# A change to a kernel

A Trainium2 kernel in Tile for eight cores. Each change is traced through the code before it is run; then its result is given, and at the end why.

## The inputs

From the reference program:

~~~python
D_MODEL = 1024
BATCH = 1
SEQ = 256
DEPTH = 2
HEAD_DIM = 64
N_MIXERS = 4
N_HEADS = D_MODEL // (N_MIXERS * HEAD_DIM)
W_A = N_HEADS * HEAD_DIM
W_B = N_HEADS * HEAD_DIM
W_C = N_HEADS * HEAD_DIM
W_D = N_HEADS * HEAD_DIM
D_MIX = W_A + W_B + W_C + W_D
IN_COLS = 3 * W_A + 2 * W_B + 3 * W_C + 3 * W_D
MOBA_BLOCK = 256
MOBA_TOPK = 3
MOBA_Q_CHUNK = 32
SGU_CHUNK = 128
CONV_WIDTH = 3
DILATED_PATTERNS = ((128, 1), (512, 4), (2048, 16))
D_FF = 2816
N_EXPERTS = 8
TOP_K = 2
MOE_BLOCK = 256
N_DENSE = (DEPTH + 1) // 2
N_MOE = DEPTH // 2
RMS_EPS = 1e-6
LN_EPS = 1e-5
ATTN_SCALE = HEAD_DIM ** -0.5
kernel_name = 'hybrid_moba_sgu_conv_dilated_moe_block'
_drawn_inputs = setup_float32
def setup_float32(seed: int = 0) -> dict:
    key = jax.random.key(0)
    ks = jax.random.split(key, 18)
    def nrm(k, shape, scale):
        return jax.random.normal(k, shape, jnp.float32) * scale
    return {
        'x': nrm(ks[0], (BATCH, SEQ, D_MODEL), 1.0),
        'g_mix': 1.0 + nrm(ks[1], (DEPTH, D_MODEL), 0.02),
        'w_in': nrm(ks[2], (DEPTH, D_MODEL, IN_COLS), D_MODEL ** -0.5),
        'sgu_ln_g': 1.0 + nrm(ks[3], (DEPTH, W_B), 0.02),
        'sgu_w': nrm(ks[4], (DEPTH, N_HEADS, SGU_CHUNK, SGU_CHUNK), SGU_CHUNK ** -0.5),
        'sgu_b': nrm(ks[5], (DEPTH, N_HEADS, SGU_CHUNK), 0.02),
        'conv_w': nrm(ks[6], (DEPTH, CONV_WIDTH, W_C), CONV_WIDTH ** -0.5),
        'w_out': nrm(ks[7], (DEPTH, D_MIX, D_MODEL), D_MIX ** -0.5),
        'g_ffn': 1.0 + nrm(ks[8], (DEPTH, D_MODEL), 0.02),
        'dense_w_gate': nrm(ks[9], (N_DENSE, D_MODEL, D_FF), D_MODEL ** -0.5),
        'dense_w_up': nrm(ks[10], (N_DENSE, D_MODEL, D_FF), D_MODEL ** -0.5),
        'dense_w_down': nrm(ks[11], (N_DENSE, D_FF, D_MODEL), D_FF ** -0.5),
        'router_w': nrm(ks[12], (N_MOE, D_MODEL, N_EXPERTS), D_MODEL ** -0.5),
        'moe_w_gate': nrm(ks[13], (N_MOE, N_EXPERTS, D_MODEL, D_FF), D_MODEL ** -0.5),
        'moe_w_up': nrm(ks[14], (N_MOE, N_EXPERTS, D_MODEL, D_FF), D_MODEL ** -0.5),
        'moe_w_down': nrm(ks[15], (N_MOE, N_EXPERTS, D_FF, D_MODEL), D_FF ** -0.5),
        'g_final': 1.0 + nrm(ks[16], (D_MODEL,), 0.02),
    }
def setup_float32(seed=0):
    import zlib
    import numpy as np
    out = dict(_drawn_inputs(seed))
    spreads = {}
    factors = {'sgu_ln_g': 3.694, 'sgu_b': 3.52, 'g_final': 2.862}
    for name, (base, spread) in spreads.items():
        noise = np.random.default_rng([zlib.crc32(name.encode()), seed]).standard_normal(out[name].shape)
        drawn = base * np.exp(spread * noise) if base else spread * noise
        out[name] = __import__('jax').numpy.asarray(drawn.astype(out[name].dtype))
    for name, factor in factors.items():
        out[name] = (out[name] * factor).astype(out[name].dtype)
    return out
def setup_inputs():
    return {k: jnp.asarray(v).astype(jnp.bfloat16) for k, v in setup_float32(0).items()}
~~~

## The kernel

This version passes the check below. Lines that stand in the diff are not repeated here, as marked.

~~~python
import numpy as np
import concourse.bass as bass
from concourse import mybir
BF = mybir.dt.bfloat16
F32 = mybir.dt.float32
I32 = mybir.dt.int32
ACTF = mybir.ActivationFunctionType
ALU = mybir.AluOpType
AX = mybir.AxisListType
ALL = ("core_a", "core_b", "hbm")
CAP = 96
NEG = -1.0e30
def input_shard_spec():
    return {
        "conv_w": (None, None, ALL),
        "sgu_ln_g": (None, ALL),
        "w_out": (None, None, ALL),
        "dense_w_gate": (None, None, ALL),
        "dense_w_up": (None, None, ALL),
        "dense_w_down": (None, None, ALL),
        "moe_w_gate": (None, ALL, None, None),
        "moe_w_up": (None, ALL, None, None),
        "moe_w_down": (None, ALL, None, None),
    }
def _tables():
    i = np.arange(256)[:, None]
    j = np.arange(256)[None, :]
    d = i - j
    causal = d >= 0
    cnt_d = (causal & (d <= 128)).astype(int) + (causal & (d % 4 == 0)) + (causal & (d % 16 == 0))
    per_core = np.zeros((8, 128, 384 + 8 + 1), np.float32)
    for c in range(8):
        cnt = causal.astype(int) if c < 4 else cnt_d
        b = np.where(cnt > 0, np.log(np.maximum(cnt, 1)), NEG).astype(np.float32)
# ... lines 35 to 55 stand in the diff
    with tc.sbuf_pool(name="sb", bufs=1) as sb, tc.psum_pool(name="ps", bufs=1) as ps, \
            tc.sbuf_pool(name="wk", bufs=1) as wk:
# ... lines 58 to 131 stand in the diff
        mgs = ins["moe_w_gate"][0, 0].rearrange("(t p) f -> p t f", p=128)
# ... lines 133 to 176 stand in the diff
        rxy = sb.tile([128, 2, 8, 256], BF, name="rxy", tag="m3")
        ry = [rxy[:, 0], recv_tile([128, 8, 256], BF, "ry1")[:]]
        rx = [rxy[:, 1], recv_tile([128, 8, 256], BF, "rx1")[:]]
        rss = [recv_tile([128, 8, 2], F32, f"rss{n}") for n in range(2)]
        ract = sb.tile([128, 3, 8, 256], BF, name="ract", tag="m0")
        rxt = recv_tile([128, 8, 2, 128], BF, "rxt")
        rlg = recv_tile([128, 8, 18], F32, "rlg")
        rfs = recv_tile([128, 8, 2], F32, "rfs")
        bufs = [*rst, rxy, ry[1], rx[1], *rss, ract, rxt, rlg, rfs]
        rmo, rfin = ry[1], rxt
        NS = 2 + 2 + 2 + 2 + 3 + 2 + 1 + 2
        with tc.collective(replica_groups=GROUP, shared_outs=[b[:] for b in bufs], sems=NS) as cc:
            sems = list(cc.sems)
            def gather(dst, src):
                s = sems.pop(0)
                inc = cc.remote_dma_broadcast_einops(dst, src, remote_sem=s, repeat="R p f -> S p R f")
                cc.wait_inc(s, inc, acquire=[dst])
            def rstd_from(ss, name):
                r = wk.tile([128, 2], F32, name=name)
                V.tensor_scalar(r[:], ss, 1e-6, None, ALU.add)
                G.tensor_tensor(r[:], r[:], negh[:], ALU.pow)
                return r
            def bcast(r, name):
                dg = wk.tile([128, 2, 128], F32, name="dg")
                pb = ps.tile([128, 256], F32, name="pb", tag="pb")
                for t in range(2):
                    V.tensor_scalar(dg[:, t, :], identf, r[:, t:t + 1], None, ALU.mult)
                    T.matmul(pb[:, t * 128:(t + 1) * 128], onesf, dg[:, t, :], start=True, stop=True)
                rb = wk.tile([128, 256], F32, name="rbc")
                S.copy(rb[:], pb[:])
                return rb
            def send_x(n, psum, resid_in, gcol, resid_out):
                rg = wk.tile([128, 256], F32, name="rg", tag="rg")
                V.tensor_scalar(rg[:], resid_in[:], gslf[:, gcol:gcol + 1], None, ALU.mult)
                xg = wk.tile([128, 256], BF, name="xg")
                V.scalar_tensor_tensor(xg[:], psum[:], gslf[:, gcol:gcol + 1], rg[:], ALU.mult, ALU.add)
                gather(rx[n], xg[:])
                V.tensor_tensor(resid_out[:], psum[:], resid_in[:], ALU.add)
                sq = wk.tile([128, 256], BF, name="sq")
                V.tensor_tensor(sq[:], resid_out[:], resid_out[:], ALU.mult)
                pss = ps.tile([128, 2], F32, name="pss", tag="pb")
                for t in range(2):
                    T.matmul(pss[:, t:t + 1], sq[:, t * 128:(t + 1) * 128], onesb[:, 0:1], start=True, stop=True)
                ss = wk.tile([128, 2], F32, name="ss")
                S.mul(ss[:], pss[:], 1.0 / 1024.0)
                gather(rss[n][:], ss[:])
            def recv_rstd(n):
# ... lines 224 to 233 stand in the diff
                px = ps.tile([128, 256], BF, name="px", tag=f"p{k % 2}")
# ... lines 235 to 273 stand in the diff
                T.matmul(psc[:, 128:384], qT[:, 128:256], kT[:, :], start=True, stop=True)
                sc = wk.tile([128, 384], F32, name="sc", tag="u4")
                nm = wk.tile([128, 2], F32, name="nm")
                pr = wk.tile([128, 384], BF, name="pr")
                zz = wk.tile([128, 2], F32, name="zz")
                dz = wk.tile([128, 2, 128], BF, name="dz")
                rz = wk.tile([128, 2], F32, name="rz")
                for t, (a, b) in enumerate([(0, 128), (128, 384)]):
                    V.tensor_tensor_reduce(sc[:, a:b], psc[:, a:b], bias[:, a:b], -1.0, 3.0e38, ALU.add, ALU.min,
                                           nm[:, t:t + 1])
                    S.activation(pr[:, a:b], sc[:, a:b], ACTF.Exp, scale=-1.0, bias=nm[:, t:t + 1],
                                 accum_out=zz[:, t:t + 1])
                    V.reciprocal(rz[:, t:t + 1], zz[:, t:t + 1])
                    V.tensor_scalar(dz[:, t, :], ident[:], rz[:, t:t + 1], None, ALU.mult)
                ppt = ps.tile([128, 384], F32, name="ppt", tag="p6")
                T.matmul(ppt[:, 0:128], pr[:, 0:128], dz[:, 0, :], start=True, stop=True)
                T.matmul(ppt[:, 128:256], pr[:, 128:256], dz[:, 1, :], start=True, stop=True)
                T.matmul(ppt[:, 256:384], pr[:, 256:384], dz[:, 1, :], start=True, stop=True)
                pT = wk.tile([128, 384], BF, name="pT")
                S.copy(pT[:], ppt[:])
                po = ps.tile([64, 256], F32, name="po", tag="p0")
# ... lines 295 to 319 stand in the diff
                for t in range(2):
                    V.tensor_scalar(vn[:, t, :], vB[:, t, :], mean[:, t:t + 1], var[:, t:t + 1], ALU.subtract, ALU.mult)
                psv = ps.tile([128, 256], F32, name="psv", tag="p1")
                for t in range(2):
# ... lines 324 to 339 stand in the diff
                m = 128 if j < 2 else 96
                pgu = ps.tile([128, 2, 256], F32, name="pgu", tag=f"p{3 + j}")
                for n, w in enumerate((wg, wu)):
                    for k in range(8):
                        lw = w[:, k, j:256:2] if j < 2 else w[:, k, 256:352]
                        T.matmul(pgu[0:m, n, :], lw, rx[0][:, k, :], start=k == 0, stop=k == 7)
                gs = wk.tile([128, 2, 256], F32, name="gs", tag="u1")
                V.tensor_tensor(gs[0:m], pgu[0:m], rb1[0:m].unsqueeze(1).broadcast_to([m, 2, 256]), ALU.mult)
                sl = wk.tile([128, 256], F32, name="sl", tag="u3", bufs=2)
                S.activation(sl[0:m], gs[0:m, 0, :], ACTF.Silu)
                at = wk.tile([128, 256], BF, name="at", bufs=2)
                V.tensor_tensor(at[0:m], sl[0:m], gs[0:m, 1, :], ALU.mult)
                gather(ract[0:m, j, :, :], at[0:m, :])
            px2 = ps.tile([128, 256], F32, name="px2", tag="p2")
            n = 0
            for j in range(3):
                m = 128 if j < 2 else 96
                for R in range(8):
# ... lines 358 to 371 stand in the diff
                    T.matmul(px3[:, t, :], ry[1][:, R, t * 128:(t + 1) * 128], wo[1][:, R, :], start=R == 0, stop=R == 7)
            px3T = ps.tile([128, 256], F32, name="px3T", tag="p3")
            for R in range(8):
                T.matmul(px3T[:], wo[1][:, R, :], ry[1][:, R, :], start=R == 0, stop=R == 7)
            x3 = sb.tile([128, 2, 128], F32, name="x3")
            V.tensor_tensor(x3[:], px3[:], res2t[:], ALU.add)
            xg3 = sb.tile([128, 2, 128], BF, name="xg3")
            gbc = gbf[:, 0, :].unsqueeze(1).broadcast_to([128, 2, 128])
            V.tensor_tensor(xg3[:], x3[:], gbc, ALU.mult)
            gather(rxt[:].rearrange("p R t c -> p R (t c)"), xg3[:].rearrange("p t c -> p (t c)"))
            lgs = wk.tile([128, 18], F32, name="lgs")
            jk3 = wk.tile([128, 128], F32, name="jk3")
            for t in range(2):
                S.activation(jk3[:], x3[:, t, :], ACTF.Square, scale=1.0 / 32.0, accum_out=lgs[:, 16 + t:17 + t])
            x3g = wk.tile([128, 256], F32, name="x3g", tag="rg")
            V.tensor_tensor(x3g[:], px3T[:], resid2[:], ALU.add)
            V.tensor_scalar(x3g[:], x3g[:], gslf[:, 3:4], None, ALU.mult)
            plg = ps.tile([128, 16], F32, name="plg", tag="pb")
            for t in range(2):
                T.matmul(plg[:, t * 8:(t + 1) * 8], x3g[:, t * 128:(t + 1) * 128], rtrf[:], start=True, stop=True)
            V.tensor_copy(lgs[:, 0:16], plg[:])
            gather(rlg[:], lgs[:])
            lsum = wk.tile([128, 18], F32, name="lsum")
            V.tensor_reduce(lsum[:], rlg[:].rearrange("p R t -> p t R"), axis=AX.X, op=ALU.add)
            rstd3 = rstd_from(lsum[:, 16:18], "rstd3")
            h3 = sb.tile([128, 8, 2, 128], BF, name="h3", tag="A")
            for t in range(2):
                S.activation(h3[:, :, t, :], rxt[:, :, t, :], ACTF.Copy, scale=rstd3[:, t:t + 1])
            lg = wk.tile([128, 2, 8], F32, name="lg")
            m8 = wk.tile([128, 2, 8], F32, name="m8")
            own = wk.tile([128, 2], F32, name="own")
            dd = wk.tile([128, 2, 2], F32, name="dd")
            sel = wk.tile([128, 2], F32, name="sel")
            selb = wk.tile([128, 2], BF, name="selb")
            jk8 = wk.tile([128, 8], F32, name="jk8")
            for t in range(2):
                V.tensor_scalar(lg[:, t, :], lsum[:, t * 8:(t + 1) * 8], rstd3[:, t:t + 1], None, ALU.mult)
                V.max(m8[:, t, :], lg[:, t, :])
                V.tensor_tensor_reduce(jk8[:], lg[:, t, :], emask, 1.0, 0.0, ALU.mult, ALU.add, own[:, t:t + 1])
                V.tensor_scalar(dd[:, t, 0:1], own[:, t:t + 1], m8[:, t, 0:1], None, ALU.subtract)
                V.tensor_scalar(dd[:, t, 1:2], m8[:, t, 1:2], m8[:, t, 0:1], None, ALU.subtract)
                V.tensor_scalar(sel[:, t:t + 1], own[:, t:t + 1], m8[:, t, 1:2], None, ALU.is_ge)
            V.tensor_copy(selb[:], sel[:])
            ee = wk.tile([128, 2, 2], F32, name="ee")
            S.activation(ee[:], dd[:], ACTF.Exp)
            gate = wk.tile([128, 2], F32, name="gate")
            V.tensor_scalar(gate[:], ee[:, :, 1], 1.0, None, ALU.add)
            V.reciprocal(gate[:], gate[:])
            V.tensor_tensor(gate[:], gate[:], ee[:, :, 0], ALU.mult)
            prk = ps.tile([128, 4], F32, name="prk", tag="pb")
            T.matmul(prk[:, 0:1], tri[:], selb[:, 0:1], start=True, stop=True)
            T.matmul(prk[:, 1:2], tri[:], selb[:, 1:2], start=True, stop=False)
            T.matmul(prk[:, 1:2], onesb[:], selb[:, 0:1], start=False, stop=True)
            T.matmul(prk[:, 2:3], onesb[:], selb[:, 0:1], start=True, stop=False)
            T.matmul(prk[:, 2:3], onesb[:], selb[:, 1:2], start=False, stop=True)
            rank = wk.tile([128, 2], F32, name="rank")
            V.tensor_copy(rank[:], prk[:, 0:2])
            cnt_i = wk.tile([128, 1], I32, name="cnt_i")
            V.tensor_copy(cnt_i[:], prk[:, 2:3])
            part = sb.tile([128, 8, 2, 128], BF, name="part", tag="B")
            def expert_pass(i):
                P = wk.tile([128, 2, CAP], BF, name="P")
                PG = wk.tile([128, 2, CAP], BF, name="PG")
                for t in range(2):
                    V.tensor_scalar(P[:, t, :], iot[:, i * CAP:(i + 1) * CAP], rank[:, t:t + 1], sel[:, t:t + 1],
                                    ALU.is_equal, ALU.mult)
                    V.tensor_scalar(PG[:, t, :], P[:, t, :], gate[:, t:t + 1], None, ALU.mult)
                hg = wk.tile([128, 8, CAP], BF, name="hg", tag="u4")
                for q in range(2):
                    ph = ps.tile([128, 4, CAP], F32, name="ph", tag=f"p{q}")
                    for k in range(4):
                        for t in range(2):
                            T.matmul(ph[:, k, :], h3[:, q * 4 + k, t, :], P[:, t, :], start=t == 0, stop=t == 1)
                    V.tensor_copy(hg[:, q * 4:q * 4 + 4, :], ph[:])
                pgt = ps.tile([CAP, 256], BF, name="pgt", tag="pb")
                for t in range(2):
                    T.transpose(pgt[:, t * 128:(t + 1) * 128], PG[:, t, :], ident[:])
                SC = wk.tile([CAP, 256], BF, name="SC")
                S.copy(SC[:], pgt[:])
                act = wk.tile([128, 22, CAP], BF, name="act", tag="u1")
                for fi, (a, b) in enumerate(FG):
                    nt = (b - a) // 128
                    pg = ps.tile([128, 4, CAP], F32, name="pg", tag=f"p{2 + 2 * (fi % 2)}")
                    pu = ps.tile([128, 4, CAP], F32, name="pu", tag=f"p{3 + 2 * (fi % 2)}")
                    for (pp, w) in ((pg, mg), (pu, mu)):
                        for j in range(nt):
                            for k in range(8):
                                T.matmul(pp[:, j, :], w[:, k, a + j * 128:a + (j + 1) * 128], hg[:, k, :],
                                         start=k == 0, stop=k == 7)
                    sg = wk.tile([128, 4, CAP], F32, name="sg", tag="u3", bufs=2)
                    S.activation(sg[:, 0:nt, :], pg[:, 0:nt, :], ACTF.Silu)
                    V.tensor_tensor(act[:, a // 128:b // 128, :], sg[:, 0:nt, :], pu[:, 0:nt, :], ALU.mult)
                for h in range(2):
                    py = ps.tile([CAP, 512], F32, name="py", tag="p6")
                    for f in range(22):
                        T.matmul(py[:], act[:, f, :], md[f][:, h * 512:(h + 1) * 512], start=f == 0, stop=f == 21)
                    yv = wk.tile([CAP, 512], BF, name="yv", bufs=2)
                    V.tensor_copy(yv[:], py[:])
                    for t in range(2):
                        pp = ps.tile([128, 4, 128], F32, name="pp", tag=f"p{t}")
                        T.matmul(pp[:].rearrange("p a b -> p (a b)"), SC[:, t * 128:(t + 1) * 128], yv[:], start=True, stop=True)
                        if i == 0:
# ... lines 474 to 486 stand in the diff
            cnt = nc.values_load(cnt_i[0:1, 0:1], min_val=0, max_val=256) if hasattr(nc, "values_load") else None
            if cnt is not None:
                with tc.If(cnt > CAP):
                    expert_pass(1)
                    with tc.If(cnt > 2 * CAP):
                        expert_pass(2)
            s = sems.pop(0)
            inc = cc.remote_dma_broadcast_einops(rmo, part[:].rearrange("p S t c -> p S (t c)"), remote_sem=s,
                                                 rearrange="R p S f -> S p R f")
            cc.wait_inc(s, inc, acquire=[rmo])
            pm = ps.tile([128, 256], F32, name="pm", tag="p2")
            for R in range(8):
                T.matmul(pm[:], ident[:], rmo[:, R, :], start=R == 0, stop=R == 7)
            x4 = sb.tile([128, 2, 128], F32, name="x4")
            V.tensor_tensor(x4[:].rearrange("p t c -> p (t c)"), pm[:], x3[:].rearrange("p t c -> p (t c)"), ALU.add)
            x4g = sb.tile([128, 2, 128], BF, name="x4g")
            V.tensor_tensor(x4g[:], x4[:], gbf[:, 1, :].unsqueeze(1).broadcast_to([128, 2, 128]), ALU.mult)
            gather(rfin[:].rearrange("p R t c -> p R (t c)"), x4g[:].rearrange("p t c -> p (t c)"))
            fs = wk.tile([128, 2], F32, name="fs")
            for t in range(2):
                S.activation(jk3[:], x4[:, t, :], ACTF.Square, scale=1.0 / 32.0, accum_out=fs[:, t:t + 1])
            gather(rfs[:], fs[:])
            fsum = wk.tile([128, 2], F32, name="fsum")
            V.tensor_reduce(fsum[:], rfs[:].rearrange("p R t -> p t R"), axis=AX.X, op=ALU.add)
            rf = rstd_from(fsum[:], "rf")
            ot = sb.tile([128, 2, 8, 128], BF, name="ot", tag="A")
            V.tensor_scalar(ot[:, 0], rfin[:, :, 0, :], rf[:, 0:1], None, ALU.mult)
            S.activation(ot[:, 1], rfin[:, :, 1, :], ACTF.Copy, scale=rf[:, 1:2])
            od = outs[0][0].rearrange("(t p) (R c) -> p t R c", p=128, c=128)
            Y.dma_start(out=od[:, 0], in_=ot[:, 0])
            S.dma_start(out=od[:, 1], in_=ot[:, 1])
~~~

## The check

Each version is built for the chip and then run in the instruction-level simulator with its race detector on. The run must end, and the outputs must be finite and agree with the reference within bounds. A version can fail by a data race, a semaphore race, a deadlock, NaN or inf, wrong values, a read of memory that it has not written, or a refusal by the build. The simulator fills memory that was never written with NaN and refuses most reads of bytes that still belong to an earlier tile. Tile gives a tile its slot at its first write; tiles of one tag take their slots in the order in which the code first writes them, while other ready work may be reordered; a deadlock over slots is found when the kernel is built. The race detector takes semaphore waits and drains, with what follows from them, as order. Queue order serves between TensorE's matmuls and transposes, except in the row-tile case below; on another engine it does not order a compute instruction's write after an earlier compute instruction's read, whatever the distance. It also counts as data races, when nothing orders them, two engines on one PSUM bank and 32-partition quadrant, reads included; two matmuls from different row tiles of one tiling mode into one bank and quadrant; and two Pool instructions in which different Q7 cores both read or both write the same 16 partitions, the cores being counted from each operand's start partition. A wait on an engine's compute instruction covers its earlier compute instructions. Most reads of SBUF or PSUM bytes last written under another tensor's name are refused, padding included.

## Change 1, to the kernel above

~~~diff
--- before.py
+++ after.py
@@ -35,21 +35,13 @@
         per_core[c, :, 0:128] = b[0:128, 0:128]
         per_core[c, :, 128:384] = b[128:256, :]
         per_core[c, :, 384 + c] = 1.0
-    com = np.zeros((128, 4, 128), np.float32)
-    p = np.arange(128)[:, None]
-    f = np.arange(128)[None, :]
-    com[:, 0, :] = p == f
-    com[:, 1, :] = p < f
-    com[:, 2, :] = 1.0
-    com[:, 3, :] = p <= f
-    return per_core, com
+    return per_core
 def kernel(tc, ins, outs):
     nc = tc.nc
     V, S, G, T, Y = nc.vector, nc.scalar, nc.gpsimd, nc.tensor, nc.sync
     GROUP = [list(range(8))]
-    per_core_np, com_np = _tables()
+    per_core_np = _tables()
     t_core = nc.inline_tensor(per_core_np, name="tab_core")
-    t_com = nc.inline_tensor(com_np, name="tab_com")
     SYNC = mybir.DependencyInfo(mybir.DependencyClass.Sync, mybir.DependencyReason.DATA)
     def after(dma, inst):
         tc.add_manual_dep(dma.ins, inst.ins.name, SYNC, reason="pace")
@@ -58,74 +50,66 @@
         pid = Y.partition_id()
         x_tok = sb.tile([128, 2, 1024], BF, name="x_tok", tag="B")
         Y.dma_start(out=x_tok[:], in_=ins["x"][0].rearrange("(t p) d -> p t d", p=128))
-        com = sb.tile([128, 4, 128], F32, name="com")
-        S.dma_start(out=com[:], in_=t_com[:])
-        gm, gf = [], []
-        gall = sb.tile([128, 4, 8], BF, name="gall")
-        for n, (nm, l) in enumerate([("g_mix", 0), ("g_ffn", 0), ("g_mix", 1), ("g_ffn", 1)]):
-            S.dma_start(out=gall[:, n, :], in_=ins[nm][l].rearrange("(t p) -> p t", p=128),
-                        allow_slow_non_contiguous=True)
+        gr = sb.tile([32, 128], BF, name="gr")
+        S.dma_start(out=gr[0:16, :], in_=ins["g_mix"][:].rearrange("l (t p) -> (l t) p", p=128))
+        S.dma_start(out=gr[16:32, :], in_=ins["g_ffn"][:].rearrange("l (t p) -> (l t) p", p=128))
         wi = [sb.tile([128, 8, 352], BF, name=f"wi{l}", tag=f"m{5 + l}") for l in range(2)]
         def load_wi(l):
             w = ins["w_in"][l].rearrange("(t p) d -> p t d", p=128)
             hb = pid * 64 + (pid // 4) * 1792
-            r = []
+            for t in range(0, 8, 4):
+                Y.dma_start(out=wi[l][:, t:t + 4, 192:224], in_=w[:, t:t + 4, bass.ds(pid * 32 + 1024, 32)])
+            for n in (2, 0, 1):
+                Y.dma_start(out=wi[l][:, :, n * 64:(n + 1) * 64], in_=w[:, :, bass.ds(hb + n * 256, 64)])
+            Y.dma_start(out=wi[l][:, :, 224:256], in_=w[:, :, bass.ds(pid * 32 + 768, 32)])
             for n in range(3):
-                r.append(Y.dma_start(out=wi[l][:, :, n * 64:(n + 1) * 64], in_=w[:, :, bass.ds(hb + n * 256, 64)]))
-            r.append(Y.dma_start(out=wi[l][:, :, 192:224], in_=w[:, :, bass.ds(pid * 32 + 1024, 32)]))
-            r.append(Y.dma_start(out=wi[l][:, :, 224:256], in_=w[:, :, bass.ds(pid * 32 + 768, 32)]))
-            for n in range(3):
-                r.append(Y.dma_start(out=wi[l][:, :, 256 + 32 * n:288 + 32 * n],
-                                     in_=w[:, :, bass.ds(pid * 32 + 1280 + 256 * n, 32)]))
-            return r
+                Y.dma_start(out=wi[l][:, :, 256 + 32 * n:288 + 32 * n],
+                            in_=w[:, :, bass.ds(pid * 32 + 1280 + 256 * n, 32)])
         load_wi(0)
+        gpid = G.partition_id()
         core = sb.tile([128, 393], F32, name="core")
         Y.dma_start(out=core[:], in_=t_core[bass.ds(pid, 1)].rearrange("o p f -> p (o f)"))
         bias = core[:, 0:384]
         emask = core[:, 384:392]
-        wsg, bsg, cw, lng = [], [], [], []
+        wsg2 = sb.tile([128, 2, 128], BF, name="wsg2")
+        bsg2 = sb.tile([128, 2, 128], BF, name="bsg2")
+        cw2 = sb.tile([128, 2, 4], BF, name="cw2")
         for l in range(2):
-            t1 = sb.tile([128, 128], BF, name=f"wsg{l}")
-            Y.dma_start(out=t1[:], in_=ins["sgu_w"][l, bass.ds(pid // 2, 1)].rearrange("o p f -> p (o f)"))
-            wsg.append(t1)
-            t2 = sb.tile([128, 128], BF, name=f"bsg{l}")
-            Y.dma_start(out=t2[64:96, :], in_=ins["sgu_b"][l, bass.ds(pid // 2, 1), :].broadcast_to([32, 128]))
-            bsg.append(t2)
-            t3 = sb.tile([128, 4], BF, name=f"cw{l}")
-            Y.dma_start(out=t3[96:128, 0:3], in_=ins["conv_w"][l].rearrange("k c -> c k"),
+            G.dma_start(out=wsg2[:, l, :], in_=ins["sgu_w"][l, bass.ds(gpid // 2, 1)].rearrange("o p f -> p (o f)"))
+            G.dma_start(out=bsg2[64:96, l, :], in_=ins["sgu_b"][l, bass.ds(gpid // 2, 1), :].broadcast_to([32, 128]))
+        for l in range(2):
+            G.dma_start(out=cw2[96:128, l, 0:3], in_=ins["conv_w"][l].rearrange("k c -> c k"),
                         allow_slow_non_contiguous=True)
-            Y.dma_start(out=t3[64:96, 3:4], in_=ins["sgu_ln_g"][l].unsqueeze(1))
-            cw.append(t3)
+        G.dma_start(out=cw2[64:96, :, 3], in_=ins["sgu_ln_g"][:].rearrange("l c -> c l"), allow_slow_non_contiguous=True)
         wo = [sb.tile([128, 8, 128], BF, name=f"wo{l}") for l in range(2)]
         def load_wo(l):
             w = ins["w_out"][l]
-            r = [Y.dma_start(out=wo[l][0:64, 0:4, :], in_=w[0:256].rearrange("(r p) c -> p r c", p=64)),
-                 Y.dma_start(out=wo[l][0:64, 4:8, :], in_=w[768:1024].rearrange("(r p) c -> p r c", p=64)),
-                 Y.dma_start(out=wo[l][64:96, :, :], in_=w[256:512].rearrange("(r p) c -> p r c", p=32)),
-                 Y.dma_start(out=wo[l][96:128, :, :], in_=w[512:768].rearrange("(r p) c -> p r c", p=32))]
-            return r
-        load_wo(0)
+            Y.dma_start(out=wo[l][0:64, 0:4, :], in_=w[0:256].rearrange("(r p) c -> p r c", p=64))
+            Y.dma_start(out=wo[l][0:64, 4:8, :], in_=w[768:1024].rearrange("(r p) c -> p r c", p=64))
+            Y.dma_start(out=wo[l][64:96, :, :], in_=w[256:512].rearrange("(r p) c -> p r c", p=32))
+            Y.dma_start(out=wo[l][96:128, :, :], in_=w[512:768].rearrange("(r p) c -> p r c", p=32))
         xs_tok = sb.tile([128, 2, 128], BF, name="xs_tok")
         Y.dma_start(out=xs_tok[:], in_=ins["x"][0].rearrange("(t p) d -> p t d", p=128)[:, :, bass.ds(pid * 128, 128)])
+        load_wo(0)
         wgu = sb.tile([128, 2, 8, 352], BF, name="wgu", tag="m1")
         wg, wu = wgu[:, 0], wgu[:, 1]
-        Y.dma_start(out=wg, in_=ins["dense_w_gate"][0].rearrange("(t p) d -> p t d", p=128))
-        Y.dma_start(out=wu, in_=ins["dense_w_up"][0].rearrange("(t p) d -> p t d", p=128))
+        for w_, nm in ((wg, "dense_w_gate"), (wu, "dense_w_up")):
+            for k in range(0, 8, 2):
+                Y.dma_start(out=w_[:, k:k + 2, :], in_=ins[nm][0].rearrange("(t p) d -> p t d", p=128)[:, k:k + 2, :])
         wd = sb.tile([128, 8, 3, 128], BF, name="wd", tag="m2")
         dwn = ins["dense_w_down"][0].rearrange("(R q) c -> R q c", R=8)
-        Y.dma_start(out=wd[:, :, 0:2, :].rearrange("p R j c -> p R (j c)"),
-                    in_=dwn[:, 0:256, :].rearrange("R (p j) c -> p R (j c)", j=2))
-        Y.dma_start(out=wd[0:96, :, 2, :], in_=dwn[:, 256:352, :].rearrange("R p c -> p R c"))
-        gsl = sb.tile([128, 4], BF, name="gsl")
-        for n, (nm, l) in enumerate([("g_mix", 0), ("g_ffn", 0), ("g_mix", 1), ("g_ffn", 1)]):
-            Y.dma_start(out=gsl[:, n:n + 1], in_=ins[nm][l, bass.ds(pid * 128, 128)].unsqueeze(1))
-        gb = sb.tile([128, 2, 128], BF, name="gb")
-        Y.dma_start(out=gb[:, 0, :], in_=ins["g_ffn"][1:2, bass.ds(pid * 128, 128)].broadcast_to([128, 128]))
-        Y.dma_start(out=gb[:, 1, :], in_=ins["g_final"][bass.ds(pid * 128, 128)].unsqueeze(0).broadcast_to([128, 128]))
-        rtr = sb.tile([128, 8], BF, name="rtr")
-        Y.dma_start(out=rtr[:], in_=ins["router_w"][0, bass.ds(pid * 128, 128), :])
+        for R in range(0, 8, 4):
+            Y.dma_start(out=wd[:, R:R + 4, 0:2, :].rearrange("p R j c -> p R (j c)"),
+                        in_=dwn[R:R + 4, 0:256, :].rearrange("R (p j) c -> p R (j c)", j=2))
+        for R in range(0, 8, 4):
+            Y.dma_start(out=wd[0:96, R:R + 4, 2, :], in_=dwn[R:R + 4, 256:352, :].rearrange("R p c -> p R c"))
         load_wi(1)
         load_wo(1)
+        gb = sb.tile([128, 2, 128], BF, name="gb")
+        G.dma_start(out=gb[:, 0, :], in_=ins["g_ffn"][1:2, bass.ds(gpid * 128, 128)].broadcast_to([128, 128]))
+        G.dma_start(out=gb[:, 1, :], in_=ins["g_final"][bass.ds(gpid * 128, 128)].unsqueeze(0).broadcast_to([128, 128]))
+        rtr = sb.tile([128, 8], BF, name="rtr")
+        G.dma_start(out=rtr[:], in_=ins["router_w"][0, bass.ds(gpid * 128, 128), :])
         mg = sb.tile([128, 8, 2816], BF, name="mg")
         mu = sb.tile([128, 8, 2816], BF, name="mu")
         MD = [(0, 2, "m5"), (2, 6, "m3"), (6, 9, "m2"), (9, 14, "m1"), (14, 20, "m0"), (20, 22, "m6")]
@@ -133,44 +117,62 @@
         mus = ins["moe_w_up"][0, 0].rearrange("(t p) f -> p t f", p=128)
         mds = ins["moe_w_down"][0, 0].rearrange("(i p) c -> p i c", p=128)
         FG = [(0, 512), (512, 1024), (1024, 1536), (1536, 2048), (2048, 2560), (2560, 2816)]
+        for a in range(0, 2816, 704):
+            for k in range(8):
+                Y.dma_start(out=mg[:, k, a:a + 704], in_=mgs[:, k, a:a + 704])
+                Y.dma_start(out=mu[:, k, a:a + 704], in_=mus[:, k, a:a + 704])
+        onesb = sb.tile([128, 128], BF, name="onesb")
+        V.memset(onesb[:], 1.0)
+        onesf_t = sb.tile([128, 128], F32, name="onesf")
+        V.memset(onesf_t[:], 1.0)
+        onesf = onesf_t[:]
         ident = sb.tile([128, 128], BF, name="ident")
-        V.tensor_copy(ident[:], com[:, 0, :])
-        identf = com[:, 0, :]
+        G.affine_select(out=ident[:], in_=onesb[:], pattern=[[-1, 128]], compare_op=ALU.is_equal, fill=0.0, base=0, channel_multiplier=1)
+        identf_t = sb.tile([128, 128], F32, name="identf")
+        G.affine_select(out=identf_t[:], in_=onesf, pattern=[[-1, 128]], compare_op=ALU.is_equal, fill=0.0, base=0, channel_multiplier=1)
+        identf = identf_t[:]
         tri = sb.tile([128, 128], BF, name="tri")
-        V.tensor_copy(tri[:], com[:, 1, :])
-        onesb = sb.tile([128, 128], BF, name="onesb")
-        V.tensor_copy(onesb[:], com[:, 2, :])
-        onesf = com[:, 2, :]
-        triu = com[:, 3, :]
-        gallf = sb.tile([128, 4, 8], F32, name="gallf")
-        V.tensor_copy(gallf[:], gall[:])
-        gslf = sb.tile([128, 4], F32, name="gslf")
-        G.tensor_copy(gslf[:], gsl[:])
-        gbf = sb.tile([128, 2, 128], F32, name="gbf")
-        G.tensor_copy(gbf[:], gb[:])
-        rtrf = sb.tile([128, 8], F32, name="rtrf")
-        G.tensor_copy(rtrf[:], rtr[:])
+        G.affine_select(out=tri[:], in_=onesb[:], pattern=[[1, 128]], compare_op=ALU.is_gt, fill=0.0, base=0, channel_multiplier=-1)
+        triu_t = sb.tile([128, 128], F32, name="triu")
+        G.affine_select(out=triu_t[:], in_=onesf, pattern=[[1, 128]], compare_op=ALU.is_ge, fill=0.0, base=0, channel_multiplier=-1)
+        triu = triu_t[:]
         negh = sb.tile([128, 2], F32, name="negh")
         G.memset(negh[:], -0.5)
         iot = sb.tile([128, 3 * CAP], F32, name="iot")
         G.iota(iot[:], [[1, 3 * CAP]], base=0, channel_multiplier=0, allow_small_or_imprecise_dtypes=True)
-        cwf, wT = [], []
-        for l in range(2):
-            c = sb.tile([128, 4], F32, name=f"cwf{l}")
-            G.tensor_copy(c[96:128, 0:3], cw[l][96:128, 0:3])
-            G.tensor_copy(c[64:96, 3:4], cw[l][64:96, 3:4])
-            cwf.append(c)
+        gallf = sb.tile([128, 4, 8], F32, name="gallf")
+        pgr = ps.tile([128, 32], BF, name="pgr", tag="pb")
+        T.transpose(pgr[:], gr[:], ident[0:32, 0:32])
+        V.tensor_copy(gallf[:].rearrange("p a b -> p (a b)"), pgr[:])
+        gidx = {"m0": 0, "m1": 1, "f0": 2, "f1": 3}
         resid = sb.tile([128, 256], F32, name="resid0")
-        for l in range(2):
-            pt = ps.tile([128, 128], BF, name="ptr", tag="p0")
-            T.transpose(pt[:], wsg[l][:], ident[:])
-            w = sb.tile([128, 128], BF, name=f"wT{l}")
-            V.tensor_tensor(w[:], pt[:], triu, ALU.mult)
-            wT.append(w)
-        pt = ps.tile([128, 256], BF, name="ptr2", tag="p0")
+        gslf = sb.tile([128, 4], F32, name="gslf")
+        gbf = sb.tile([128, 2, 128], F32, name="gbf")
+        rtrf = sb.tile([128, 8], F32, name="rtrf")
+        cwf2 = sb.tile([128, 2, 4], F32, name="cwf2")
+        bsf2 = sb.tile([128, 2, 128], F32, name="bsf2")
+        wT = [sb.tile([128, 128], BF, name=f"wT{l}") for l in range(2)]
+        def late_constants():
+            gm = wk.tile([128, 4, 8], F32, name="gm")
+            V.tensor_tensor(gm[:], gallf[:], emask.unsqueeze(1).broadcast_to([128, 4, 8]), ALU.mult)
+            V.tensor_reduce(gslf[:], gm[:], axis=AX.X, op=ALU.add)
+            G.tensor_copy(cwf2[96:128, :, 0:3], cw2[96:128, :, 0:3])
+            G.tensor_scalar(cwf2[64:96, :, 3], cw2[64:96, :, 3], 0.25, None, ALU.mult)
+            G.tensor_scalar(bsf2[64:96], bsg2[64:96], 0.5, None, ALU.mult)
+            for l in range(2):
+                pt = ps.tile([128, 128], BF, name="ptr", tag="p0")
+                T.transpose(pt[:], wsg2[:, l, :], ident[:])
+                V.tensor_tensor(wT[l][:], pt[:], triu, ALU.mult)
+            pt = ps.tile([128, 256], BF, name="ptr2", tag="p1")
+            for t in range(2):
+                T.transpose(pt[:, t * 128:(t + 1) * 128], xs_tok[:, t, :], ident[:])
+            S.copy(resid[:], pt[:])
+            G.tensor_copy(gbf[:], gb[:])
+            G.tensor_copy(rtrf[:], rtr[:])
+        ss0 = wk.tile([128, 2], F32, name="ss0")
+        junk = sb.tile([128, 1024], BF, name="junk", tag="m0")
         for t in range(2):
-            T.transpose(pt[:, t * 128:(t + 1) * 128], xs_tok[:, t, :], ident[:])
-        V.tensor_copy(resid[:], pt[:])
+            S.activation(junk[:], x_tok[:, t, :], ACTF.Square, scale=1.0 / 32.0, accum_out=ss0[:, t:t + 1])
         def recv_tile(shape, dt, name):
             return sb.tile(shape, dt, name=name)
         rst = [recv_tile([128, 8, 4], F32, f"rst{l}") for l in range(2)]
@@ -224,10 +226,6 @@
                 s = wk.tile([128, 2], F32, name="ssr")
                 V.tensor_reduce(s[:], rss[n][:].rearrange("p R t -> p t R"), axis=AX.X, op=ALU.add)
                 return rstd_from(s[:], "rstd")
-            ss0 = wk.tile([128, 2], F32, name="ss0")
-            junk = sb.tile([128, 1024], BF, name="junk")
-            for t in range(2):
-                S.activation(junk[:], x_tok[:, t, :], ACTF.Square, scale=1.0 / 32.0, accum_out=ss0[:, t:t + 1])
             rstd0 = rstd_from(ss0[:], "rstd")
             xT0 = sb.tile([128, 8, 256], BF, name="xT0", tag="A")
             for k in range(8):
@@ -235,39 +233,49 @@
                 for t in range(2):
                     T.transpose(px[:, t * 128:(t + 1) * 128], x_tok[:, t, k * 128:(k + 1) * 128], ident[:])
                 V.tensor_scalar(xT0[:, k, :], px[:], gallf[:, 0, k:k + 1], None, ALU.mult)
-            def mixer(l, xT, rstd):
+            late_constants()
+            def mixer(l, xT, rstd, rb):
                 W = wi[l]
-                rb = bcast(rstd, f"rb{l}")
+                ptk = ps.tile([128, 2, 96], F32, name="ptk", tag="p3")
+                for t in range(2):
+                    for k in range(8):
+                        T.matmul(ptk[:, t, :], xT[:, k, t * 128:(t + 1) * 128], W[:, k, 128:224], start=k == 0, stop=k == 7)
                 pqk = ps.tile([128, 256], F32, name="pqk", tag="p2")
                 for k in range(8):
                     T.matmul(pqk[:], W[:, k, 0:128], xT[:, k, :], start=k == 0, stop=k == 7)
-                ptk = ps.tile([128, 2, 96], F32, name="ptk", tag="p3")
-                for t in range(2):
-                    for k in range(8):
-                        T.matmul(ptk[:, t, :], xT[:, k, t * 128:(t + 1) * 128], W[:, k, 128:224], start=k == 0, stop=k == 7)
                 pz2 = ps.tile([128, 256], F32, name="pz2", tag="p4")
                 for k in range(8):
                     T.matmul(pz2[:], W[:, k, 224:352], xT[:, k, :], start=k == 0, stop=k == 7)
+                def gelu2(out, z, p0, p1, shape, tag, accum=None):
+                    w1 = wk.tile([128] + shape, F32, name="gl" + tag)
+                    w_ = w1[p0:p1]
+                    V.tensor_tensor(w_, z, z, ALU.mult)
+                    V.tensor_scalar(w_, w_, 0.044715, 1.0, ALU.mult, ALU.add)
+                    V.tensor_tensor(w_, w_, z, ALU.mult)
+                    S.activation(w_, w_, ACTF.Tanh, scale=0.7978845608028654)
+                    if accum is None:
+                        V.scalar_tensor_tensor(out, w_, 1.0, z, ALU.add, ALU.mult)
+                    else:
+                        for t in range(2):
+                            V.scalar_tensor_tensor(out[:, t, :], w_[:, t, :], 1.0, z[:, t, :], ALU.add, ALU.mult,
+                                                   accum_out=accum[:, t:t + 1])
+                zv = wk.tile([128, 2, 32], F32, name="zv")
+                vB = wk.tile([128, 2, 32], F32, name="vB")
+                st = wk.tile([128, 4], F32, name="st")
+                vA = wk.tile([128, 2, 64], BF, name="vA")
+                jk = wk.tile([128, 32], F32, name="jk")
+                for t in range(2):
+                    V.tensor_scalar(zv[:, t, :], ptk[:, t, 64:96], rstd[:, t:t + 1], None, ALU.mult)
+                gelu2(vB[:], zv[:], 0, 128, [2, 32], "v", st)
+                for t in range(2):
+                    V.tensor_tensor_reduce(jk[:], vB[:, t, :], vB[:, t, :], 1.0, 0.0, ALU.mult, ALU.add, st[:, 2 + t:3 + t])
+                gather(rst[l][:], st[:])
+                for t in range(2):
+                    S.activation(vA[:, t, :], ptk[:, t, 0:64], ACTF.Copy, scale=rstd[:, t:t + 1])
                 qT = wk.tile([64, 256], BF, name="qT")
                 kT = wk.tile([64, 256], BF, name="kT")
                 V.scalar_tensor_tensor(qT[:], pqk[0:64, :], 0.125, rb[0:64, :], ALU.mult, ALU.mult)
                 V.tensor_tensor(kT[:], pqk[64:128, :], rb[64:128, :], ALU.mult)
-                vB = wk.tile([128, 2, 32], F32, name="vB")
-                st = wk.tile([128, 4], F32, name="st")
-                vA = wk.tile([128, 2, 64], BF, name="vA")
-                jk = wk.tile([128, 32], F32, name="jk")
-                for t in range(2):
-                    S.activation(vB[:, t, :], ptk[:, t, 64:96], ACTF.Gelu_apprx_tanh, scale=rstd[:, t:t + 1],
-                                 accum_out=st[:, t:t + 1])
-                for t in range(2):
-                    V.tensor_tensor_reduce(jk[:], vB[:, t, :], vB[:, t, :], 1.0, 0.0, ALU.mult, ALU.add, st[:, 2 + t:3 + t])
-                gather(rst[l][:], st[:])
-                z2 = wk.tile([128, 256], F32, name="z2")
-                V.tensor_tensor(z2[:], pz2[:], rb[:], ALU.mult)
-                gu = wk.tile([128, 256], F32, name="gu")
-                S.activation(gu[64:96, :], z2[0:32, :], ACTF.Gelu_apprx_tanh)
-                for t in range(2):
-                    S.activation(vA[:, t, :], ptk[:, t, 0:64], ACTF.Copy, scale=rstd[:, t:t + 1])
                 yT = wk.tile([128, 256], BF, name="yT")
                 psc = ps.tile([128, 384], F32, name="psc", tag="p5")
                 T.matmul(psc[:, 0:128], qT[:, 0:128], kT[:, 0:128], start=True, stop=True)
@@ -295,25 +303,29 @@
                 T.matmul(po[:, 0:128], vA[:, 0, :], pT[:, 0:128], start=True, stop=True)
                 T.matmul(po[:, 128:256], vA[:, 0, :], pT[:, 128:256], start=True, stop=False)
                 T.matmul(po[:, 128:256], vA[:, 1, :], pT[:, 256:384], start=False, stop=True)
-                V.tensor_copy(yT[0:64, :], po[:])
+                z2 = wk.tile([128, 256], F32, name="z2")
+                V.tensor_tensor(z2[:], pz2[:], rb[:], ALU.mult)
+                gu = wk.tile([128, 256], F32, name="gu")
+                gelu2(gu[64:96, :], z2[0:32, :], 0, 32, [256], "u")
                 zc = wk.tile([128, 258], F32, name="zc")
                 G.memset(zc[96:128, 0:2], 0.0)
                 V.tensor_tensor(zc[96:128, 2:258], z2[64:96, :], z2[96:128, :], ALU.mult)
                 y1 = wk.tile([128, 256], F32, name="y1")
                 y2 = wk.tile([128, 256], F32, name="y2", tag="y2")
-                cv = cwf[l]
+                cv = cwf2[:, l]
                 G.tensor_scalar(y1[96:128, :], zc[96:128, 2:258], cv[96:128, 2:3], None, ALU.mult)
                 V.scalar_tensor_tensor(y2[96:128, :], zc[96:128, 1:257], cv[96:128, 1:2], y1[96:128, :], ALU.mult, ALU.add)
                 V.scalar_tensor_tensor(y1[96:128, :], zc[96:128, 0:256], cv[96:128, 0:1], y2[96:128, :], ALU.mult, ALU.add)
                 V.tensor_tensor(yT[96:128, :], y1[96:128, :], z2[32:64, :], ALU.mult)
+                S.copy(yT[0:64, :], po[:])
                 sm = wk.tile([128, 4], F32, name="sm")
                 V.tensor_reduce(sm[:], rst[l][:].rearrange("p R t -> p t R"), axis=AX.X, op=ALU.add)
                 mean = wk.tile([128, 2], F32, name="mean")
                 V.tensor_scalar(mean[:], sm[:, 0:2], 1.0 / 256.0, None, ALU.mult)
                 msq = wk.tile([128, 2], F32, name="msq")
-                V.tensor_tensor(msq[:], mean[:], mean[:], ALU.mult)
+                V.scalar_tensor_tensor(msq[:], mean[:], 0.25, mean[:], ALU.mult, ALU.mult)
                 var = wk.tile([128, 2], F32, name="var")
-                V.scalar_tensor_tensor(var[:], sm[:, 2:4], 1.0 / 256.0, msq[:], ALU.mult, ALU.subtract)
+                V.scalar_tensor_tensor(var[:], sm[:, 2:4], 0.25 / 256.0, msq[:], ALU.mult, ALU.subtract)
                 V.tensor_scalar(var[:], var[:], 1e-5, None, ALU.add)
                 G.tensor_tensor(var[:], var[:], negh[:], ALU.pow)
                 vn = wk.tile([128, 2, 32], BF, name="vn")
@@ -324,16 +336,16 @@
                     T.matmul(psv[64:96, t * 128:(t + 1) * 128], vn[:, t, :], wT[l][:], start=True, stop=True)
                 sv = wk.tile([128, 2, 128], F32, name="sv", tag="y2")
                 V.scalar_tensor_tensor(sv[64:96], psv[64:96, :].rearrange("p (t c) -> p t c", t=2), cv[64:96, 3:4],
-                                       bsg[l][64:96, :].unsqueeze(1).broadcast_to([32, 2, 128]), ALU.mult, ALU.add)
+                                       bsf2[64:96, l].unsqueeze(1).broadcast_to([32, 2, 128]), ALU.mult, ALU.add)
                 V.tensor_tensor(yT[64:96, :], sv[64:96].rearrange("p t c -> p (t c)"), gu[64:96, :], ALU.mult)
                 gather(ry[l], yT[:])
-                return yT
-            mixer(0, xT0, rstd0)
+            rb0 = bcast(rstd0, 'rb0')
+            mixer(0, xT0, rstd0, rb0)
             px1 = ps.tile([128, 256], F32, name="px1", tag="p2")
             for R in range(8):
                 T.matmul(px1[:], wo[0][:, R, :], ry[0][:, R, :], start=R == 0, stop=R == 7)
             resid1 = sb.tile([128, 256], F32, name="resid1")
-            send_x(0, px1, resid, 1, resid1)
+            send_x(0, px1, resid, 2, resid1)
             rstd1 = recv_rstd(0)
             rb1 = bcast(rstd1, "rb1")
             for j in range(3):
@@ -358,14 +370,15 @@
                     T.matmul(px2[:], wd[0:m, R, j, :], ract[0:m, j, R, :], start=n == 0, stop=n == 23)
                     n += 1
             resid2 = sb.tile([128, 256], F32, name="resid2")
-            send_x(1, px2, resid1, 2, resid2)
+            send_x(1, px2, resid1, 1, resid2)
             res2t = sb.tile([128, 2, 128], F32, name="res2t")
             prt = ps.tile([128, 256], F32, name="prt", tag="p3")
             for t in range(2):
                 T.transpose(prt[:, t * 128:(t + 1) * 128], resid2[:, t * 128:(t + 1) * 128], identf)
             V.tensor_copy(res2t[:].rearrange("p t c -> p (t c)"), prt[:])
             rstd2 = recv_rstd(1)
-            mixer(1, rx[1], rstd2)
+            rb2 = bcast(rstd2, 'rb2')
+            mixer(1, rx[1], rstd2, rb2)
             px3 = ps.tile([128, 2, 128], F32, name="px3", tag="p2")
             for t in range(2):
                 for R in range(8):
@@ -474,13 +487,11 @@
                             V.tensor_copy(part[:, h * 4:h * 4 + 4, t, :], pp[:])
                         else:
                             V.tensor_tensor(part[:, h * 4:h * 4 + 4, t, :], part[:, h * 4:h * 4 + 4, t, :], pp[:], ALU.add)
-            for (a, b) in FG:
-                Y.dma_start(out=mg[:, :, a:b], in_=mgs[:, :, a:b])
-                Y.dma_start(out=mu[:, :, a:b], in_=mus[:, :, a:b])
             md = {}
             for (a, b, tg) in MD:
                 t_ = sb.tile([128, b - a, 1024], BF, name=f"md{a}", tag=tg)
-                Y.dma_start(out=t_[:], in_=mds[:, a:b, :])
+                for f in range(a, b):
+                    Y.dma_start(out=t_[:, f - a, :], in_=mds[:, f, :])
                 for f in range(a, b):
                     md[f] = t_[:, f - a, :]
             expert_pass(0)
~~~

### Trace

1. The hunks, in order:
 - `_tables` drops `com`, and `t_com` goes.
 - Loads: `gr` [32,128] replaces `gall`/`gsl`. `wi` column pieces are reordered. `wsg2`, `bsg2`, `cw2`, `gb`, `rtr` come from the Pool queue, all but `cw2` with `gpid`. `wgu` and `wd` are split. `mg`/`mu` loads move up in 704-column pieces.
 - Constants: memsets and `affine_select` make `onesb`, `onesf`, `ident`, `identf`, `tri`, `triu`. `pgr` takes tag pb. `late_constants` uses p0 and p1. `junk` takes tag m0 and moves before the collective.
 - Mixer: `rb` becomes an argument, `ptk` is issued first, `gelu2` replaces the Gelu table, and factors 0.25 and 0.5 appear.
 - `send_x` columns become 2 and 1. `md` loads are split per `f`.

2. Are any load columns or rows missed? `wi`: 0:192 by n=2,0,1; 192:224 in t=0:4 and 4:8; 224:256; then 256:288, 288:320, 320:352. All 352 are written. `wgu`: k=0,2,4,6, two each. `wd`: R=0:4 and 4:8 for both parts. `mg`/`mu`: a=0, 704, 1408, 2112, the last ending at 2816, k=0..7. `md` writes `f - a` for every f, 0 to 21. Each source slice uses the indices of its destination.

3. Do the gain indices agree? `gr` rows are 0-7 g_mix[0], 8-15 g_mix[1], 16-23 g_ffn[0], 24-31 g_ffn[1]. The transpose gives [128,32], so `gallf[:, n, :]` has n=0 mix0, 1 mix1, 2 ffn0, 3 ffn1. `xT0` uses 0. After mixer 0, the feed-forward needs ffn0, and `send_x(0, px1, resid, 2, resid1)` takes column 2. Mixer 1 needs mix1, column 1. `x3g` keeps `gslf[:, 3:4]`, ffn1. `gslf` is the sum over k of `gallf` times `emask`, one-hot at the core, hence g[n][128c+p]. The unused `gidx` does nothing.

4. Is the `gr` transpose legal? Input [32,128] bf16, identity `ident[0:32, 0:32]`, output [128,32] bf16 in one bank. The PSUM page's rule for 2-byte transposes wants unit step, even runs and aligned starts: 32 elements from 0 satisfy it. Both DMAs into `gr` cover rows 0-31.

5. Do the masks match? `ident`: p - f == 0. `tri`: pattern +1, multiplier -1, f - p > 0, so p < f. `triu`: f - p >= 0, so p <= f. These are the removed tables. Their inputs are SBUF tiles written by Vector memsets under their own names, and the Pool instructions have no PSUM operand.

6. Who writes the small tiles? `cw2[96:128, l, 0:3]` for both l and `cw2[64:96, :, 3]` are written, and `late_constants` reads exactly these. `cwf2[96:128, :, 0:3]`, `cwf2[64:96, :, 3]` and `bsf2[64:96]` are later read over the same ranges. `bsg2[64:96]` is written for l=0,1. Nothing unwritten is read. Pool instructions at starts 96 and 64 stand beside full-partition ones, as the copies into `cwf{l}` stood beside `iota` and `negh`; semaphores for these tile accesses come from Tile, with no critical section.

7. Does the GELU arithmetic close? `w_` is z², then 0.044715z²+1, then times z, then tanh(0.79788·…). The last op gives (tanh+1)·z, twice GELU. So `st[:,0:2]` sums 2v and `st[:,2:4]` sums 4v². `mean` is 2μ; `msq` = 0.25·4μ² = μ²; `var` = 0.25·4·E[v²] - μ², the true variance, so 1e-5 keeps its weight. `vn` = 2(v-μ)·rstd. `sv` = 2·psv_true·0.25g + 0.5b, half the true value. `gu` is twice. The product is exact in scale.

8. Could `gelu2` have a quadrant or layout fault? For "u", `w_` and `z` both start at partition 0 and the output at 64. The inputs share a quadrant, so this is no A instruction of the Vector page. For "v" everything starts at 0. The accumulator goes to SBUF columns t:t+1 of `st`; `tensor_tensor_reduce` fills 2 and 3, so all four columns exist before `gather(rst[l][:], st[:])`.

9. Does `junk` in m0 collide with remote writes into `ract`? `junk` is 2048 bytes, written by two activations, issued before `with tc.collective(... shared_outs=...)`. `ract` takes the slot as a shared output, and its acquisition follows the release of `junk`. Peers wait for the collective's ready signals, so a remote write comes after both activations. `ract` reads cover `[0:m, j, R, :]`, exactly the gathered ranges. This holds because the block moved ahead of the collective. The acquisition depends only on x_tok's DMA and the activations, no cycle.

10. PSUM slots: `pgr` in pb comes before the first `bcast` pb. `px` alternates p0/p1, `ptr` twice in p0, `ptr2` in p1, then `po` p0 and `psv` p1. Each predecessor has a finite reader earlier in code. `ptk` runs t=0 to its end before t=1 starts in its bank, so the second `first_mm` harms no open group. `rbc` has one slot: rb0's readers end in mixer 0, rb1's in the dense part, and rb2 is written after them.

11. Semaphores: pops remain rst, ry, rx, rss twice each, ract three, rxt, rlg, part, rfin, rfs: 16 = NS. Their order is unchanged.

12. Is there space? In padded bytes, new: `gr` 256, three fp32 masks 1536, `bsf2` 1024, `zv` 256, `glv` 256, `glu` 1024, `gm` 128, total 4480. Removed: `com` 2048, `junk` 2048, `gall` 64, `gsl` 32, one each of `cw` and `cwf` 64, total 4256. Growth is 224. The `sb` pool sums to 182272: `mg`+`mu` 90112, m0-m3 and m5/m6 49152, A+B 8192, `rx1`+`ry1`+`rxt` 12288, the rest 22528. `wk` sums to 30080. Together 212352, against about 212,800. It fits with about 450 bytes.

13. Other ordering: `S.copy(yT[0:64, :], po[:])` and the Vector writes to `yT` touch different partitions, and the gather follows all. `resid` and `wT` are written in `late_constants` before their readers. The moved `mg`/`mu` loads write untagged tiles with no earlier owner.

14. No fault is established. The riskiest new access is `junk` in `ract`'s slot, closed by its place before the collective's acquisition. The remaining doubts are the thin space margin and builder acceptance of `accum_out` on `scalar_tensor_tensor`. The forecast is a pass.

Verdict before the run: it passes the check (chance of passing: 77 in 100).

### Result

The version passed the check.

## Why change 1 passed

A near version deadlocked:

~~~text
concourse.bass_interp.DeadlockException: Deadlock detected!
Tile junk_284 (needed by I-285, InstActivation from kernel.py::228) is waiting for a slot of tag 'm0' of pool 'sb' (bufs=1); all of that tag's slots are held by ract_276.
Tile zc_746 (needed by I-747, InstMemset from kernel.py::311) is waiting for a slot of tag 'zc' (without tag= or offset=, a tile's tag is its name) of pool 'wk' (bufs=1); all of that tag's slots are held by zc_445.
Tile md2_870 (needed by I-871, InstDMACopy from kernel.py::494) is waiting for a slot of tag 'm3' of pool 'sb' (bufs=1); all of that tag's slots are held by rxy_271.
[cut]
~~~

From that version to this one:

~~~diff
--- before.py
+++ after.py
@@ -170,4 +170,8 @@
             G.tensor_copy(gbf[:], gb[:])
             G.tensor_copy(rtrf[:], rtr[:])
+        ss0 = wk.tile([128, 2], F32, name="ss0")
+        junk = sb.tile([128, 1024], BF, name="junk", tag="m0")
+        for t in range(2):
+            S.activation(junk[:], x_tok[:, t, :], ACTF.Square, scale=1.0 / 32.0, accum_out=ss0[:, t:t + 1])
         def recv_tile(shape, dt, name):
             return sb.tile(shape, dt, name=name)
@@ -223,8 +227,4 @@
                 V.tensor_reduce(s[:], rss[n][:].rearrange("p R t -> p t R"), axis=AX.X, op=ALU.add)
                 return rstd_from(s[:], "rstd")
-            ss0 = wk.tile([128, 2], F32, name="ss0")
-            junk = sb.tile([128, 1024], BF, name="junk", tag="m0")
-            for t in range(2):
-                S.activation(junk[:], x_tok[:, t, :], ACTF.Square, scale=1.0 / 32.0, accum_out=ss0[:, t:t + 1])
             rstd0 = rstd_from(ss0[:], "rstd")
             xT0 = sb.tile([128, 8, 256], BF, name="xT0", tag="A")
~~~

The place most easily broken is slot `m0`. The change gives `junk` the tag "m0", which `ract` also uses and the `md14` tile (f = 14 to 19) uses later. The pool has `bufs=1`, and, as the checker's rules state, tiles of one tag are first written in code order.

In this version `S.activation(junk[:], x_tok[:, t, :], ACTF.Square, ...)` stands before `with tc.collective(... shared_outs=[b[:] for b in bufs], sems=NS)`. `junk` takes the slot first and is released after two activations that need only `x_tok`. Then `ract` takes it as a shared output.

The near version kept the same tag but placed those lines after the collective was entered. Its message says `junk_284` waits for 'm0', held by `ract_276`. `ract` can be released only after its last reads, the `px2` matmuls. Those need `rx[0]`, then `ry[0]`, then mixer 0, then `rstd0`, then `ss0`, which the `junk` activations write: a cycle. The waits of `zc_746` and `md2_870` are likely consequences, since mixer 1 and the `md` loads come later.

The original `junk` also stood inside the collective, but had no tag and so its own slot. The move is thus what permits the sharing. Values hold too: the doubled GELU is undone by 0.25 and 0.5, and the gain columns follow the new `gr` order.

On a chip. No chip run of this version is shown, and a pass in the simulator leaves that open.

The trace in hindsight. Step 9 decided it: it placed both `junk` writes before the collective and noted that "This holds because the block moved ahead of the collective". The near version's deadlock confirms this. Recounted, step 12 gives growth 4480 - 4256 = 224 and 182272 + 30080 = 212352 bytes, about 450 below about 212,800; step 11 gives 16 pops for `NS` = 16. Step 6 partly leaned on the earlier `cwf{l}` copies rather than a rule for Pool starts 96 and 64. The result settles, for the checker only, that point and step 14's two doubts: the space margin, and `accum_out` on `scalar_tensor_tensor`.

To carry over. When a scratch tile is given the tag of a collective's shared output in a pool with `bufs=1`, check that its first write stands before the collective is entered and that nothing needed to release it depends on the collective, or, if it is first written after that, that nothing needed to release the shared output depends on it.
